# A change to a kernel

A Trainium2 kernel in Tile for eight cores. Each change is traced through the code before it is run; then its result is given, and at the end why.

## The inputs

From the reference program:

~~~python
D_MODEL = 1024
BATCH = 1
SEQ = 1024
DEPTH = 1
MIX_WIDTH = D_MODEL
RET_WIDTH = MIX_WIDTH // 2
RET_HEADS = 4
RET_HEAD_DIM = RET_WIDTH // RET_HEADS
SB_WIDTH = MIX_WIDTH - RET_WIDTH
SB_HEADS = 8
SB_HEAD_DIM = SB_WIDTH // SB_HEADS
IN_PROJ_WIDTH = 4 * RET_WIDTH + 3 * SB_WIDTH
RET_CHUNK = 128
SB_BLOCK = 128
ROPE_BASE = 10000.0
N_EXPERTS = 32
TOP_K = 4
D_FF = D_MODEL
SWIGLU_LIMIT = 7.0
SWIGLU_ALPHA = 1.702
MOE_BLOCK = 128
EPS = 1e-6
kernel_name = "hymba_retention_stickbreaking_moe"
_drawn_inputs = setup_float32
def setup_float32(seed: int = 0) -> dict:
    key = jax.random.key(0)
    ks = jax.random.split(key, 16)
    f32 = jnp.float32
    nrm = lambda k, shape, scale: jax.random.normal(k, shape, f32) * scale
    return {
        "x": nrm(ks[0], (BATCH, SEQ, D_MODEL), 1.0),
        "attn_norm_g": 1.0 + nrm(ks[1], (DEPTH, D_MODEL), 0.02),
        "w_in": nrm(ks[2], (DEPTH, D_MODEL, IN_PROJ_WIDTH), D_MODEL ** -0.5),
        "ret_norm_g": 1.0 + nrm(ks[3], (DEPTH, RET_HEADS, RET_HEAD_DIM), 0.02),
        "sb_q_norm_g": 1.0 + nrm(ks[4], (DEPTH, SB_HEAD_DIM), 0.02),
        "sb_k_norm_g": 1.0 + nrm(ks[5], (DEPTH, SB_HEAD_DIM), 0.02),
        "w_out": nrm(ks[6], (DEPTH, MIX_WIDTH, D_MODEL), MIX_WIDTH ** -0.5),
        "ffn_norm_g": 1.0 + nrm(ks[7], (DEPTH, D_MODEL), 0.02),
        "w_router": nrm(ks[8], (DEPTH, D_MODEL, N_EXPERTS), D_MODEL ** -0.5),
        "b_router": nrm(ks[9], (DEPTH, N_EXPERTS), 0.01),
        "w_gate_up": nrm(ks[10], (DEPTH, N_EXPERTS, D_MODEL, 2 * D_FF), D_MODEL ** -0.5),
        "b_gate_up": nrm(ks[11], (DEPTH, N_EXPERTS, 2 * D_FF), 0.02),
        "w_down": nrm(ks[12], (DEPTH, N_EXPERTS, D_FF, D_MODEL), D_FF ** -0.5),
        "b_down": nrm(ks[13], (DEPTH, N_EXPERTS, D_MODEL), 0.02),
    }
def setup_float32(seed=0):
    import zlib
    import numpy as np
    out = dict(_drawn_inputs(seed))
    spreads = {}
    factors = {'sb_q_norm_g': 3.553,
     'sb_k_norm_g': 3.606,
     'b_gate_up': 5.857,
     'b_down': 6.631,
     'ret_norm_g': 3.289,
     'b_router': 3.039}
    for name, (base, spread) in spreads.items():
        noise = np.random.default_rng([zlib.crc32(name.encode()), seed]).standard_normal(out[name].shape)
        drawn = base * np.exp(spread * noise) if base else spread * noise
        out[name] = __import__('jax').numpy.asarray(drawn.astype(out[name].dtype))
    for name, factor in factors.items():
        out[name] = (out[name] * factor).astype(out[name].dtype)
    return out
def setup_inputs():
    return {k: jnp.asarray(v).astype(jnp.bfloat16) for k, v in setup_float32(0).items()}
~~~

## The kernel

This version passes the check below. Parts that the changes do not touch are left out, as marked.

~~~python
import numpy as np
import concourse.bass as bass
import concourse.tile as tile
from concourse import mybir
from concourse.libnrt import PhysicalAddress
from concourse.replica_groups import get_dma_mask_from_physical, logical_to_physical_core_id
F32 = mybir.dt.float32
BF = mybir.dt.bfloat16
I32 = mybir.dt.int32
AF = mybir.ActivationFunctionType
OP = mybir.AluOpType
AX = mybir.AxisListType
GROUPS = [list(range(8))]
EPS = 1e-6
CAP = 192
NB = 8
D = 1024
def input_shard_spec():
    ax = ("core_a", "core_b", "hbm")
    return {
        "x": (None, ax, None),
        "w_gate_up": (None, ax, None, None),
        "b_gate_up": (None, ax, None),
        "w_down": (None, ax, None, None),
    }
def _consts():
# ... lines 27 to 44 left out
    ones = np.ones((128, 128))
# ... lines 46 to 53 left out
    iota1 = np.tile(np.arange(1, CAP + 1, dtype=np.float32)[None, :], (128, 1)).astype(bf)
# ... lines 55 to 61 left out
def kernel(tc, ins, outs):
    nc = tc.nc
    out = outs[0]
    C = {k: nc.inline_tensor(v, name="c_" + k) for k, v in _consts().items()}
    TT = nc.vector.tensor_tensor
    TS = nc.vector.tensor_scalar
    STT = nc.vector.scalar_tensor_tensor
    ACT = nc.scalar.activation
    MM = nc.tensor.matmul
    GT = nc.gpsimd.tensor_tensor
    PSUM = bass.MemoryType.PSUM
    PC = ((0, 256), (256, 512), (768, 256))
    partial = [nc.dram_tensor(f"partial{h}", [1024 + CAP, w], BF) for h, (_, w) in enumerate(PC)]
    xn_all = nc.dram_tensor("xn_all", [1024, D], BF)
    ET = mybir.EngineType
    def after(ins, dep):
        tc.add_manual_dep(ins.ins, dep.ins.name, mybir.DependencyInfo(mybir.DependencyClass.Sync, mybir.DependencyReason.DATA),
                          reason="order")
    def a2a(outt, inn, pattern, kind="rearrange"):
        with tc.collective(replica_groups=GROUPS, shared_outs=[outt], sems=1) as cc:
            (rv,) = cc.sems
            inc = cc.remote_dma_broadcast_einops(outt, inn, remote_sem=rv, **{kind: pattern})
            cc.wait_inc(rv, inc, acquire=[outt])
    from contextlib import ExitStack
    es = ExitStack()
    with es:
        es.enter_context(tc.manual_schedule(engines={ET.PE, ET.Activation, ET.DVE, ET.SP}))
        nc.scalar.preload_act_table_set("natural_log_exp_and_others")
        cst = es.enter_context(tc.tile_pool(name="cst", bufs=1))
        wgu_p = es.enter_context(tc.tile_pool(name="wgu", bufs=2))
        wd_p = es.enter_context(tc.tile_pool(name="wd", bufs=1))
# ... lines 93 to 96 left out
        ap_ = att.enter_context(tc.tile_pool(name="att", bufs=1))
        x_own = ap_.tile([128, D], BF, name="x_own")
        ld(x_own[:], ins["x"][0])
        g1 = ap_.tile([128, D], BF, name="g1")
        lda(g1[:], ins["attn_norm_g"][0:1, :].to_broadcast([128, D]))
        cb = cst.tile([128, 8, 128], BF, name="cb")
        lda(cb[:], C["cb"][:, :, :])
        ident, nge, rlt, ones, nones, bd, psw, mneg = (cb[:, i, :] for i in range(8))
        epst = cst.tile([128, 1], F32, name="epst")
# ... lines 106 to 108 left out
        w_sb = ap_.tile([128, NB, 576], BF, name="w_sb")
# ... lines 110 to 116 left out
        gcol = cst.tile([128, 2], BF, name="gcol")
        ldg(gcol[0:64, 0:1], ins["sb_q_norm_g"].rearrange("a d -> d a"), allow_slow_non_contiguous=True)
        ldg(gcol[64:128, 0:1], ins["sb_k_norm_g"].rearrange("a d -> d a"), allow_slow_non_contiguous=True)
        gcf = cst.tile([128, 1], F32, name="gcf")
        nc.gpsimd.tensor_scalar(gcf[0:64], gcol[0:64, 0:1], 0.125, None, OP.mult)
        nc.gpsimd.tensor_copy(gcf[64:128], gcol[64:128, 0:1])
        cs = ap_.tile([128, 2, 1024], F32, name="cs")
        intra = ap_.tile([128, 128], F32, name="intra")
        dec = ap_.tile([128, 4], F32, name="dec")
        gr = ap_.tile([128, 64], BF, name="gr")
        xTs = [ap_.tile([128, 512], BF, name=f"xTs{i}") for i in range(2)]
        xT = [ap_.tile([128, 8, 4, 128], BF, name=f"xT{i}") for i in range(2)]
        qkT = ap_.tile([128, 1024], BF, name="qkT")
        kT = ap_.tile([64, 1024], BF, name="kT")
        wk_ctx = tc.tile_pool(name="wk", bufs=2)
        wk = wk_ctx.__enter__()
        ps_ctx = tc.tile_pool(name="ps", bufs=1, space=PSUM)
        ps = ps_ctx.__enter__()
        def bank():
            return ps.tile([128, 512], F32, name="A", bufs=4)
        spb = ap_.tile([128, 36, 128], BF, name="spb")
        junk = spb[:, 0:8, :].rearrange("p a b -> p (a b)")
        s1 = ap_.tile([128, 1], F32, name="s1")
# ... lines 140 to 143 left out
        for i in range(2):
            s = slice(i * 512, (i + 1) * 512)
            STT(xno[:, s], x_own[:, s], s1[:], g1[:, s], OP.mult, OP.mult)
            tp = ps.tile([128, 4, 128], BF, name="A", bufs=4)
            for k in range(4):
                nc.tensor.transpose(tp[:, k, :], xno[:, i * 512 + k * 128:i * 512 + (k + 1) * 128], ident)
            nc.scalar.copy(xTs[i][:], tp[:].rearrange("p k t -> p (k t)"))
        def warm(n, bank_):
            for _ in range(n):
                MM(bank_, ident, cb[:, 0:4, :].rearrange("p a b -> p (a b)"), start=True, stop=True)
        wb = ps.tile([128, 512], F32, name="po")
# ... lines 155 to 161 left out
        probe = cst.tile([1, 4], BF, name="probe")
        m0 = nc.gpsimd.tensor_copy(probe[:], xT[1][0:1, 7, 3, 0:4])
        zt = cst.tile([128, 512], BF, name="zt")
        nc.gpsimd.memset(zt[:], 0.0)
        def zero(h, dep=None):
            w = PC[h][1]
            d_ = ld(partial[h][0:1152, :].rearrange("(p a) c -> p a c", p=128), zt[:, 0:w].unsqueeze(1).to_broadcast([128, 9, w]))
            if dep is not None:
                after(d_, dep)
            ld(partial[h][1152:1024 + CAP, :], zt[0:CAP - 128, 0:w])
# ... lines 172 to 179 left out
        fm = [bank() for _ in range(4)] + [ps.tile([128, 512], F32, name="B", bufs=3)] + [ps.tile([128, 512], F32, name="po")]
        def inproj(i, j):
            t, h = divmod(j, 2)
            m = None
            for k in range(4):
                m = MM(fm[j][:], w_sb[:, i * 4 + k, t * 128:(t + 1) * 128], xT[i][:, 4 * h:4 * h + 4, k, :],
                       start=i == 0 and k == 0, stop=i == 1 and k == 3)
            return m
        sb_tmp = {}
        pr_holder = {}
        def qk_sq(h):
            q2 = wk.tile([128, 512], BF, name="ls")
            ACT(q2[:], fm[h][:], AF.Square)
            sb_tmp[h] = q2
        def qk_norm(h):
            s = slice(h * 512, (h + 1) * 512)
            pst = ps.tile([128, 512], F32, name="B", bufs=3)
            MM(pst[:], bd, sb_tmp[h][:], start=True, stop=True)
            rsd = wk.tile([128, 512], F32, name="le")
            ACT(rsd[:], pst[:], AF.Ln, bias=epst[:], scale=1.0 / 64)
            ACT(rsd[:], rsd[:], AF.Exp, scale=-0.5)
            STT(qkT[:, s], fm[h][:], gcf[:], rsd[:], OP.mult, OP.mult)
        def k_down(h):
            s = slice(h * 512, (h + 1) * 512)
            pk = ps.tile([64, 512], F32, name="B", bufs=3)
            MM(pk[:], cb[:, 0, 64:128], qkT[:, s], start=True, stop=True)
            nc.scalar.copy(kT[:, s], pk[:])
            ab = wk.tile([128, 2, 512], BF, name="ab", bufs=4)
            for i in range(2):
                TT(ab[:, i, :], fm[2 + h][:], cs[:, i, s], OP.mult)
            pr_holder[(0, h)] = ab
# ... lines 211 to 224 left out
        wgus, wds = [], []
        def load_wgu(e, pool, dep=None, n=8):
            wgu = pool.tile([128, 8, 2048], BF, name="wgu")
            src = ins["w_gate_up"][0][e].rearrange("(k p) c -> p k c", p=128)
            for k in range(n):
                d_ = ld(wgu[:, k, :], src[:, k, :])
                if dep is not None and k == 0:
                    after(d_, dep)
            wgus.append(wgu)
        def more_wgu(e, ks, dep=None):
            src = ins["w_gate_up"][0][e].rearrange("(k p) c -> p k c", p=128)
            for i, k in enumerate(ks):
                d_ = ld(wgus[e][:, k, :], src[:, k, :])
                if dep is not None and i == 0:
                    after(d_, dep)
        def load_wd(e, pool, dep=None):
            wd = pool.tile([128, 8, D], BF, name="wd")
            src = ins["w_down"][0][e].rearrange("(k p) c -> p k c", p=128)
            for k in range(0, 8, 2):
                d_ = ld(wd[:, k:k + 2, :], src[:, k:k + 2, :])
                if dep is not None and k == 0:
                    after(d_, dep)
            wds.append(wd)
        wo = ap_.tile([128, 8, D], BF, name="wo")
        for k in range(0, 8, 2):
            ld(wo[:, k:k + 2, :], ins["w_out"][0].rearrange("(k p) d -> p k d", p=128)[:, k:k + 2, :])
        g2 = ap_.tile([128, D], BF, name="g2")
        ld(g2[:], ins["ffn_norm_g"][0:1, :].to_broadcast([128, D]))
        g2c = ap_.tile([128, 8], BF, name="g2c")
        ld(g2c[:], ins["ffn_norm_g"][0].rearrange("(k p) -> p k", p=128), allow_slow_non_contiguous=True)
        wrt = ap_.tile([128, 8, 32], BF, name="wrt")
        ld(wrt[:], ins["w_router"][0].rearrange("(k p) e -> p k e", p=128))
        brt = ap_.tile([128, 32], BF, name="brt")
        ld(brt[:], ins["b_router"][0:1, :].to_broadcast([128, 32]))
        bdn = ap_.tile([32, D], BF, name="bdn")
        ld(bdn[:], ins["b_down"][0])
        identf = cst.tile([128, 128], F32, name="identf")
        ld(identf[:], C["identf"][:, :])
        iota1 = cst.tile([128, CAP], BF, name="iota1")
        ld(iota1[:], C["iota1"][:, :])
        tokv = cst.tile([128, 8, 3], BF, name="tokv")
        ld(tokv[:], C["tokv"][:, :, :])
        padr = cst.tile([128, 2], F32, name="padr")
        ld(padr[:, 0:1], C["padrow"][0:128])
        ld(padr[0:CAP - 128, 1:2], C["padrow"][128:CAP])
        bgu = cst.tile([128, 4, 8, 2], BF, name="bgu")
        for e in range(4):
            ld(bgu[:, e], ins["b_gate_up"][0][e].rearrange("(f p t) -> p f t", p=128, t=2), allow_slow_non_contiguous=True)
        load_wgu(0, wgu_p)
        load_wd(0, wd_p)
        bguf = cst.tile([128, 4, 8, 2], F32, name="bguf")
        nc.gpsimd.tensor_copy(bguf[:], bgu[:])
        wrf = ap_.tile([128, 8, 32], F32, name="wrf")
        GT(wrf[:], wrt[:], g2c[:].unsqueeze(2).to_broadcast([128, 8, 32]), OP.mult)
        ret_send = ap_.tile([128, 8, 66], BF, name="ret_send")
        ret_recv = ap_.tile([128, 8, 66], BF, name="ret_recv")
        sb_send = ap_.tile([128, 8, 64], BF, name="sb_send")
        sb_recv = ap_.tile([128, 8, 64], BF, name="sb_recv")
        rT = [ap_.tile([128, 1024], BF, name=f"rT{t}") for t in range(2)]
        vv = ap_.tile([128, 8, 128], BF, name="vv")
        rg = ap_.tile([128, 8, 64], F32, name="rg")
        slg = ap_.tile([128, 8, 64], F32, name="slg")
        kd = ap_.tile([128, 8, 128], BF, name="kd")
        sc = ap_.tile([128, 8, 128], BF, name="sc")
        st = ap_.tile([128, 8, 64], F32, name="st")
        stb = ap_.tile([128, 8, 64], BF, name="stb")
        rss = ap_.tile([128, 8], F32, name="rss")
        dfr, late = [], []
        def rot_mul(t, h):
            s = slice(h * 512, (h + 1) * 512)
            ab = wk.tile([128, 2, 512], BF, name="ab", bufs=4)
            for i in range(2):
                TT(ab[:, i, :], fm[2 + 2 * t + h][:], cs[:, i, s], OP.mult)
            pr_holder[(t, h)] = ab
        def rot_mm(t, h):
            s = slice(h * 512, (h + 1) * 512)
            ab = pr_holder[(t, h)]
            pb = ps.tile([128, 512], F32, name="B", bufs=3)
            MM(pb[:], ident, ab[:, 0, :], start=True, stop=False)
            MM(pb[:], psw, ab[:, 1, :], start=False, stop=True)
            dfr.append(lambda: nc.scalar.copy(rT[t][:, s], pb[:]))
        def vg(b2):
            pv = ps.tile([128, 2, 192], F32, name="B", bufs=3)
            for bb in range(2):
                b = b2 * 2 + bb
                for k in range(8):
                    MM(pv[:, bb, :], xT[k // 4][:, b, k % 4, :], w_sb[:, k, 384:576], start=k == 0, stop=k == 7)
            b = b2 * 2
            dfr.append(lambda: (nc.vector.tensor_copy(vv[:, b:b + 2, :], pv[:, :, 0:128]),
                                nc.scalar.copy(rg[:, b:b + 2, :], pv[:, :, 128:192])))
        def gate0():
            nc.gpsimd.tensor_scalar(slg[:], rg[:], -1.0, 40.0, OP.mult, OP.min)
        def gate():
            ACT(slg[:], slg[:], AF.Exp)
            ACT(slg[:], slg[:], AF.Ln, bias=1.0)
            ACT(slg[:], slg[:], AF.Exp, scale=-1.0)
            GT(rg[:], rg[:], gr[:].unsqueeze(1).to_broadcast([128, 8, 64]), OP.mult)
            GT(slg[:], slg[:], rg[:], OP.mult)
        def kdt():
            tp = ps.tile([128, 8, 128], BF, name="B", bufs=3)
            for b in range(8):
                nc.tensor.transpose(tp[:, b, :], rT[1][:, b * 128:(b + 1) * 128], ident)
            dfr.append(lambda: ACT(kd[:], tp[:], AF.Copy, scale=dec[:, 1:2]))
        def scores(h):
            pb = ps.tile([128, 4, 128], F32, name="B", bufs=3)
            for i in range(4):
                b = slice((h * 4 + i) * 128, (h * 4 + i + 1) * 128)
                MM(pb[:, i, :], rT[1][:, b], rT[0][:, b], start=True, stop=True)
            dfr.append(lambda: TT(sc[:, h * 4:h * 4 + 4, :], pb[:], intra[:].unsqueeze(1).to_broadcast([128, 4, 128]), OP.mult))
        def kvs():
            pb = ps.tile([128, 8, 64], F32, name="B", bufs=3)
            for b in range(7):
                MM(pb[:, b, :], kd[:, b, :], vv[:, b, 0:64], start=True, stop=True)
            def ev():
                nc.vector.tensor_copy(st[:, 1, :], pb[:, 0, :])
                for b in range(1, 7):
                    STT(st[:, b + 1, :], st[:, b, :], dec[:, 2:3], pb[:, b, :], OP.mult, OP.add)
                nc.gpsimd.tensor_copy(stb[:, 1:8, :], st[:, 1:8, :])
            dfr.append(ev)
        def rout():
            pb = ps.tile([128, 8, 64], F32, name="B", bufs=3)
            for b in range(8):
                MM(pb[:, b, :], sc[:, b, :], vv[:, b, 0:64], start=True, stop=b == 0)
                if b:
                    MM(pb[:, b, :], rT[0][:, b * 128:(b + 1) * 128], stb[:, b, :], start=False, stop=True)
            def ev():
                r2 = cs[:, 1, 0:512].rearrange("p (b f) -> p b f", b=8)
                ACT(r2, pb[:], AF.Square, scale=dec[:, 0:1])
                late.append(lambda: ev2(r2))
            def ev2(r2):
                STT(ret_send[:, :, 0:64], pb[:], dec[:, 0:1], slg[:], OP.mult, OP.mult)
                nc.vector.tensor_reduce(rss[:], r2, AX.X, OP.add)
                nc.gpsimd.tensor_copy(ret_send[:, :, 64], rss[:])
                g_ = GT(ret_send[:, :, 65], rss[:], ret_send[:, :, 64], OP.subtract)
                a2a(ret_recv[:], ret_send[:], "R P S F -> S P R F")
                zero(0, g_)
                zero(2)
# ... lines 362 to 365 left out
        NCH = 9
        zs, les, wws = {}, {}, {}
        def zmm(c):
            z = bank()
            for i in range(4):
                q, k = pairs[c * 4 + i]
                MM(z[:, i * 128:(i + 1) * 128], kT[:, k * 128:(k + 1) * 128], qkT[0:64, q * 128:(q + 1) * 128],
                   start=True, stop=q != k)
                if q == k:
                    MM(z[:, i * 128:(i + 1) * 128], ident, mneg, start=False, stop=True)
            zs[c] = z
        def sb1(c):
            z = zs[c]
            zc = wk.tile([128, 512], F32, name="zc")
            TS(zc[:], z[:], 40.0, None, OP.min)
            le = wk.tile([128, 512], F32, name="le")
            ACT(le[:], zc[:], AF.Exp)
            ACT(le[:], le[:], AF.Ln, bias=1.0)
            les[c] = (le, zc)
        def sb2(c):
            z, (le, zc) = zs[c], les[c]
            TT(spb[:, c * 4:c * 4 + 4, :].rearrange("p a b -> p (a b)"), z[:], le[:], OP.max)
            ls = wk.tile([128, 512], BF, name="ls")
            TT(ls[:], zc[:], le[:], OP.subtract)
            les[c] = ls
        def sb2r(c):
            R = bank()
# ... lines 393 to 408 left out
            def acc(a, b, src):
                MM(R[:, a * 128:b * 128], nones, spb[:, src:src + 1, :].to_broadcast([128, b - a, 128]), start=first[0],
                   stop=False, skip_group_check=True)
                first[0] = False
            for o in old:
                acc(*o)
            MM(R[:], nge, spb[:, c * 4:c * 4 + 4, :], start=first[0], stop=False, skip_group_check=True)
            first[0] = False
            for o in new:
                acc(*o)
            MM(R[:], ident, les[c][:], start=False, stop=True, skip_group_check=True)
            zs[c] = R
            zs[c] = R
        def sb2b(c):
            ww = wk.tile([128, 4, 128], BF, name="ww")
            ACT(ww[:].rearrange("p a b -> p (a b)"), zs[c][:], AF.Exp)
            wws[c] = ww
        def sb3(c):
            for i in range(4):
                q, k = pairs[c * 4 + i]
                if k == q:
                    pr_holder[("po", q)] = True
                MM(pr_holder["po"][:, q, :], wws[c][:, i, :], vv[:, k, 64:128], start=k == q, stop=k == 0)
                if k == 0 and q % 2 == 1:
                    dfr.append(lambda q=q: pr_holder.update(snd=nc.vector.tensor_copy(sb_send[:, q - 1:q + 1, :], pr_holder["po"][:, q - 1:q + 1, :])))
        resid = cst.tile([128, D], F32, name="resid")
        xn = cst.tile([128, D], BF, name="xn")
        Wd = cst.tile([128, 8, 4], F32, name="Wd")
        W4 = cst.tile([128, 8, 4], F32, name="W4")
# ... lines 438 to 443 left out
        def own_norm():
            rsq = ap_.tile([128, 4], F32, name="rsq")
            sv_ = ret_recv[:, :, 64:66].rearrange("p (h t) o -> p h t o", t=2)
            nc.vector.tensor_reduce(rsq[:], sv_, AX.XY, OP.add)
            ACT(rsq[:], rsq[:], AF.Ln, bias=epst[:], scale=1.0 / 128)
            ACT(rsq[:], rsq[:], AF.Exp, scale=-0.5)
            TT(rn.rearrange("p h (t f) -> p h t f", t=2), ret_recv[:, :, 0:64].rearrange("p (h t) f -> p h t f", t=2),
               rsq[:].unsqueeze(2).unsqueeze(3).to_broadcast([128, 4, 2, 64]), OP.mult)
        def own_tr():
            tp = ps.tile([128, 4, 128], BF, name="B", bufs=3)
            for h in range(4):
                nc.tensor.transpose(tp[:, h, :], rn[:, h, :], ident)
            nc.vector.tensor_copy(mixT[:, 0:4, :], tp[:])
        def out2(hs, first, last):
            for n in range(2):
                s = slice(n * 512, (n + 1) * 512)
                for h in hs:
                    MM(p2[n][:], mixT[:, h, :], wo[:, h, s], start=False, stop=last and h == hs[-1])
        zmm(0)
        vg(0)
# ... lines 464 to 471 left out
        for c in range(NCH + 3):
# ... lines 473 to 499 left out
            if c >= 3:
                if c == 3:
                    pr_holder["po"] = ps.tile([128, 8, 64], F32, name="po")
# ... lines 503 to 506 left out
        for n in range(2):
            MM(p2[n][:], ident, x_own[:, n * 512:(n + 1) * 512], start=True, stop=False)
        own_tr()
        out2([0, 1, 2, 3], False, False)
        a2a(sb_recv[:], sb_send[:], "R P S F -> S P R F")
        load_wgu(1, wgu_p, pr_holder["snd"], 6)
        wb = ps.tile([128, 512], F32, name="B", bufs=3)
        warm(8, wb[:])
        tp = ps.tile([128, 4, 128], BF, name="B", bufs=3)
        sbv = sb_recv[:].rearrange("p r f -> p (r f)")
        for h in range(4):
            sbt = nc.tensor.transpose(tp[:, h, :], sbv[:, h * 128:(h + 1) * 128], ident)
        nc.vector.tensor_copy(mixT[:, 4:8, :], tp[:])
        out2([4, 5, 6, 7], False, True)
        x2s = resid
        ss2 = ap_.tile([128, 2], F32, name="ss2")
        b0 = ap_.tile([128, 1], F32, name="b0")
        pT = [ps.tile([128, 4, 128], F32, name="A", bufs=4) for _ in range(2)]
        for n in range(2):
            s = slice(n * 512, (n + 1) * 512)
            nc.scalar.copy(x2s[:, s], p2[n][:])
            ACT(jk, x2s[:, s], AF.Square, accum_out=ss2[:, n:n + 1])
            for k in range(4):
                nc.tensor.transpose(pT[n][:, k, :], x2s[:, (n * 4 + k) * 128:(n * 4 + k + 1) * 128], identf[:])
        TT(xg2[:, 0:512], x2s[:, 0:512], g2[:, 0:512], OP.mult)
        TS(b0[:], ss2[:, 0:1], 1.0 / D, EPS, OP.mult, OP.add)
        nc.vector.tensor_copy(x2T[:, 0:4, :], pT[0][:])
        TT(xg2[:, 512:], x2s[:, 512:], g2[:, 512:], OP.mult)
        nc.scalar.copy(x2T[:, 4:8, :], pT[1][:])
        ssq = ap_.tile([128, 1], F32, name="ssq")
        ACT(ssq[:], ss2[:, 1:2], AF.Ln, bias=b0[:], scale=1.0 / D)
        ACT(ssq[:], ssq[:], AF.Exp, scale=-0.5)
        TS(xn[:, 0:512], xg2[:, 0:512], ssq[:], None, OP.mult)
        ACT(xn[:, 512:], xg2[:, 512:], AF.Copy, scale=ssq[:])
        pl = ps.tile([128, 32], F32, name="B", bufs=3)
        for k in range(8):
            MM(pl[:], x2T[:, k, :], wrf[:, k, :], start=k == 0, stop=k == 7)
        lg = ap_.tile([128, 32], F32, name="lg")
        STT(lg[:], pl[:], ssq[:], brt[:], OP.mult, OP.add)
        t8 = ap_.tile([128, 8], F32, name="t8")
        nc.vector.max(t8[:], lg[:])
        nmx = ap_.tile([128, 1], F32, name="nmx")
        TS(nmx[:], t8[:, 0:1], -1.0, None, OP.mult)
        ee = ap_.tile([128, 32], F32, name="ee")
        ACT(ee[:], lg[:], AF.Exp, bias=nmx[:])
        nc.scalar.preload_act_table(AF.Sigmoid)
        ws = ap_.tile([128, 1], F32, name="ws")
        wdv = Wd[:].rearrange("p a b -> p (a b)")
        STT(wdv, lg[:], t8[:, 3:4], ee[:], OP.is_ge, OP.mult, accum_out=ws[:])
        nc.vector.reciprocal(ws[:], ws[:])
        wdone = TS(wdv, wdv, ws[:], None, OP.mult)
        XC = ((0, 320), (320, 1024))
        xa = [xn_all[:, a:b] for a, b in XC]
        with tc.collective(replica_groups=GROUPS, shared_outs=[W4[:], xn_all[:, :]], sems=3) as cc:
            i1 = cc.remote_dma_broadcast_einops(xa[0], xn[:, 0:320], remote_sem=cc.sems[1], repeat="R p c -> S (R p) c", exact_deps=True)
            i0 = cc.remote_dma_broadcast_einops(W4[:], Wd[:], remote_sem=cc.sems[0], rearrange="R p S a -> S p R a")
# ... lines 563 to 567 left out
        pw = ps.tile([32, 128], F32, name="B", bufs=3)
        nc.tensor.transpose(pw[:], wdv, identf[:])
        WTb = ap_.tile([32, 128], BF, name="WTb")
        nc.scalar.copy(WTb[:], pw[:])
        for n in range(2):
            s = slice(n * 512, (n + 1) * 512)
            MM(p2[n][:], WTb[:], bdn[:, s], start=False, stop=True, skip_group_check=True)
            nc.scalar.copy(resid[:, s], p2[n][:])
        mk = cst.tile([128, 8, 4], BF, name="mk")
        TS(mk[:], W4[:], 0.0, None, OP.is_gt)
        pp = ps.tile([128, 8, 4], F32, name="B", bufs=3)
        MM(pp[:], rlt, mk[:], start=True, stop=False)
        for b in range(7):
            MM(pp[:, b + 1:, :], ones, mk[:, b:b + 1, :].to_broadcast([128, 7 - b, 4]), start=False, stop=b == 6)
        wt = cst.tile([128, 4, 8], F32, name="wt")
        nc.vector.tensor_copy(wt[:], W4[:].rearrange("p b e -> p e b"))
        tw = cst.tile([128, 4, 8, 5], BF, name="tw")
        nc.vector.tensor_copy(tw[:, :, :, 0:3], tokv[:].unsqueeze(1).to_broadcast([128, 4, 8, 3]))
        nc.vector.tensor_copy(tw[:, :, :, 3], wt[:])
        TT(tw[:, :, :, 4], wt[:], tw[:, :, :, 3], OP.subtract)
        pm = cst.tile([128, 8, 4], F32, name="pm")
        STT(pm[:], pp[:], 1.0, mk[:], OP.add, OP.mult)
        ps_ctx.__exit__(None, None, None)
        wk_ctx.__exit__(None, None, None)
        att.close()
        wgu2_p = es.enter_context(tc.tile_pool(name="wgu2", bufs=1))
        wd2_p = es.enter_context(tc.tile_pool(name="wd2", bufs=2))
        with tc.tile_pool(name="mo", bufs=2) as mo, tc.tile_pool(name="mo1", bufs=1) as m1, \
                tc.tile_pool(name="ps3", bufs=1, space=PSUM) as ps:
            pgs = [ps.tile([128, 2, CAP], F32, name=f"pg{i}") for i in range(3)]
            yps = [ps.tile([128, 2, CAP], F32, name=f"yp{i}") for i in range(2)]
            for p in pgs + yps:
                nc.scalar.copy(p[:].rearrange("p a b -> p (a b)"), zt[:, 0:2 * CAP])
            MT = ((0, 128), (128, CAP - 128))
            igs, xgs, full = {}, {}, [False]
            si = m1.tile([128, 4, 2, 5], F32, name="si")
            Ss, gis, igd = {}, {}, {}
            def sbuild(e, bs=range(8)):
                if bs[0] == 0:
                    Ss[e] = mo.tile([128, 8, CAP], BF, name="S", bufs=3)
                S = Ss[e]
                for b in bs:
                    TS(S[:, b, :], iota1[:], pm[:, b, e:e + 1], None, OP.is_equal)
            def idx(e):
                S = Ss[e]
                pi2 = ps.tile([128, 2, 5], F32, name="pi")
                pis_ = [pi2[:, 0, :], pi2[:, 1, :]]
                for t, (o, m) in enumerate(MT):
                    pi = pis_[t]
                    for b in range(8):
                        MM(pi[0:m], S[:, b, o:o + m], tw[:, e, b, :], start=b == 0, stop=b == 7)
                for t, (o, m) in enumerate(MT):
                    ig = m1.tile([128, 1], I32, name=f"ig{e}{t}")
                    with nc.allow_low_precision("integer index"):
                        igd[e] = nc.vector.tensor_reduce(ig[0:m], pis_[t][0:m, 0:2], AX.X, OP.add)
                    igs[2 * e + t] = ig
                for t, (o, m) in enumerate(MT):
                    ig = igs[2 * e + t]
                    nc.scalar.copy(si[0:m, e, t, :], pis_[t][0:m])
                    xg = m1.tile([128, D], BF, name=f"xg{e % 2}{t}")
                    gis[e] = nc.gpsimd.indirect_dma_start(xg[0:m], None, xn_all[:, :], bass.IndirectOffsetOnAxis(ap=ig[0:m, 0:1], axis=0))
                    xgs[2 * e + t] = xg
            sbuild(0)
            sbuild(1, range(4))
            idx(0)
            sbuild(1, range(4, 8))
            def dyn(ap, e):
                return ap if full[0] else ap.shape_from_register(sr[e])
            pcnt = ps.tile([128, 4], F32, name="pi")
            for b in range(8):
                MM(pcnt[:], ones, mk[:, b, :], start=b == 0, stop=b == 7)
            cnt = m1.tile([128, 4], I32, name="cnt")
            TS(cnt[:], pcnt[:], float(CAP), 1.0, OP.min, OP.max)
            mxc = m1.tile([128, 1], F32, name="mxc")
            nc.vector.tensor_reduce(mxc[:], pcnt[:], AX.X, OP.max)
            wb = ps.tile([128, 512], F32, name="pt", bufs=2)
            idx(1)
            warm(6, wb[:])
            sbuild(2)
            sbuild(3)
            more = m1.tile([128, 1], F32, name="more")
            TS(more[:], mxc[:], float(CAP), None, OP.is_gt)
            for r in range(2, -(-1024 // CAP)):
                STT(more[:], mxc[:], float(r * CAP), more[:], OP.is_gt, OP.add)
            morei = m1.tile([128, 1], I32, name="morei")
            nc.vector.tensor_copy(morei[:], more[:])
            wv = m1.tile([128, 4, 2], F32, name="wv")
            fi = m1.tile([128, 4, 2, 2], F32, name="fi")
            isx = m1.tile([128, 4, 2], I32, name="isx")
            def scat_idx(es=slice(0, 4)):
                for t, (o, m) in enumerate(MT):
                    p = slice(0, m)
                    nc.gpsimd.tensor_tensor(wv[p, es, t], si[p, es, t, 3], si[p, es, t, 4], OP.add)
                    nc.gpsimd.tensor_tensor(fi[p, es, t, 0], si[p, es, t, 0], si[p, es, t, 1], OP.add)
                    nc.gpsimd.tensor_scalar(fi[p, es, t, 1], si[p, es, t, 2], -1.0, 1.0, OP.mult, OP.add)
                    nc.gpsimd.tensor_scalar(fi[p, es, t, 1], fi[p, es, t, 1], padr[p, t:t + 1], None, OP.mult)
            def scat_int(es=slice(0, 4)):
                for t, (o, m) in enumerate(MT):
                    nc.vector.tensor_tensor(isx[0:m, es, t], fi[0:m, es, t, 0], fi[0:m, es, t, 1], OP.add)
            nreg = [nc.tensor.value_load(cnt[0:1, e:e + 1], min_val=1, max_val=CAP) for e in range(4)]
            sr = [nc.tensor.shape_register(e) for e in range(4)]
            xgT, hT, ybuf, ys = {}, {}, {}, {}
            npg = [0]
            lastsc = []
            def XT(e):
                xgT[e] = mo.tile([128, 8, CAP], BF, name="xgT")
                for t, (o, m) in enumerate(MT):
                    pt = ps.tile([128, 8, 128], BF, name="pt", bufs=2)
                    for k in range(8):
                        nc.tensor.transpose(pt[:, k, 0:m], xgs[2 * e + t][0:m, k * 128:(k + 1) * 128], ident[0:m, 0:m])
                    if t == 0:
                        nc.vector.tensor_copy(xgT[e][:, :, o:o + m], pt[:, :, 0:m])
                    else:
                        nc.scalar.copy(xgT[e][:, :, o:o + m], pt[:, :, 0:m])
                if not full[0]:
                    nc.tensor.move_shape([sr[e]], [[(1, nreg[e])]])
                hT[e] = mo.tile([128, 8, CAP], BF, name="hT")
            def GU(e, f2, fine=False):
                ga = mo.tile([128, 2, CAP], BF, name="ga", bufs=3)
                up = mo.tile([128, 2, CAP], BF, name="up", bufs=2)
                sg = mo.tile([128, 2, CAP], BF, name="sg", bufs=2)
                for i in range(2):
                    f = f2 * 2 + i
                    pg = pgs[npg[0] % 3]
                    npg[0] += 1
                    wv_ = wgus[e][:, :, f * 256:(f + 1) * 256].rearrange("p k (c t) -> p k c t", t=2)
                    for t in range(2):
                        for k in range(8):
                            MM(dyn(pg[:, t, :], e), wv_[:, k, :, t], dyn(xgT[e][:, k, :], e),
                               start=k == 0, stop=k == 7)
                    TS(ga[:, i, :], pg[:, 0, :], bguf[:, e, f, 0:1], 7.0, OP.add, OP.min)
                    ACT(up[:, i, :], pg[:, 1, :], AF.Identity, bias=bguf[:, e, f, 1:2])
                    if fine or i == 1:
                        j = slice(i, i + 1) if fine else slice(0, 2)
                        ACT(sg[:, j], ga[:, j], AF.Sigmoid, scale=1.702)
                        TS(up[:, j], up[:, j], -7.0, 7.0, OP.max, OP.min)
                        STT(ga[:, j], up[:, j], 1.0, ga[:, j], OP.add, OP.mult)
                        TT(hT[e][:, 2 * f2 + j.start:2 * f2 + j.stop, :], ga[:, j], sg[:, j], OP.mult)
            def DN(e, h, d2s=(0, 1), split=8):
                if d2s[0] == 0:
                    ybuf[(e, h)] = mo.tile([128, 4, CAP], BF, name="yTs", bufs=3)
                yTs = ybuf[(e, h)]
                for fs in (range(split), range(split, 8)):
                    for d2 in d2s:
                        yp = yps[d2]
                        for i in range(2):
                            c0 = h * 512 + (d2 * 2 + i) * 128
                            for f in fs:
                                MM(dyn(yp[:, i, :], e), wds[e][:, f, c0:c0 + 128], dyn(hT[e][:, f, :], e),
                                   start=f == 0 and (split == 8 or i == 0), stop=f == 7, skip_group_check=split < 8)
                        if 7 in fs:
                            nc.scalar.copy(yTs[:, 2 * d2:2 * d2 + 2, :], yp[:])
            def YT(e, d0, nd, ps_):
                if d0 == 0:
                    ys[e] = mo.tile([128, 2, D], BF, name="y")
                y = ys[e]
                pt = ps.tile([128, 2, 4, 128], BF, name="pt", bufs=2)
                for t, (o, m) in enumerate(MT):
                    for d in range(nd):
                        h, dd = divmod(d0 + d, 4)
                        nc.tensor.transpose(pt[0:m, t, d, :], ybuf[(e, h)][:, dd, o:o + m], ident)
                cs_ = slice(d0 * 128, (d0 + nd) * 128)
                TS(y[:, 0, cs_], pt[:, 0, 0:nd].rearrange("p a b -> p (a b)"), wv[:, e, 0:1], None, OP.mult)
                m = MT[1][1]
                ACT(y[0:m, 1, cs_], pt[0:m, 1, 0:nd].rearrange("p a b -> p (a b)"), AF.Copy, scale=wv[0:m, e, 1:2])
                for p in ps_:
                    c0, w = PC[p]
                    sc_ = []
                    for t, (o, m) in enumerate(MT):
                        sc_.append(nc.gpsimd.indirect_dma_start(partial[p][:, :], bass.IndirectOffsetOnAxis(ap=isx[0:m, e, t:t + 1], axis=0),
                                                                y[0:m, t, c0:c0 + w], None, compute_op=OP.add))
                    tc.declare_no_dep(sc_[1].ins, sc_[0].ins, reason="one expert's slots go to distinct rows")
                    for x in sc_[:1]:
                        if lastsc and not full[0]:
                            tc.add_manual_dep(x.ins, lastsc[0].ins.name, mybir.DependencyInfo(mybir.DependencyClass.NoSync, mybir.DependencyReason.SCHED_ONLY),
                                              reason="order of the scatters")
                        if not full[0]:
                            lastsc[:] = [sc_[1]]
            more_wgu(1, [7], igd[1])
            load_wd(1, wd2_p)
            load_wgu(2, wgu2_p)
            load_wd(2, wd2_p)
            load_wgu(3, wgu_p)
            load_wd(3, wd_p)
            XT(0)
            GU(0, 0)
            idx(2)
            GU(0, 1)
            idx(3)
            scat_idx()
            GU(0, 2)
            for e in range(2):
                XT(e + 1)
                GU(e, 3)
                GU(e + 1, 0)
                DN(e, 0)
                if e == 0:
                    scat_int()
                DN(e, 1, (0,))
                YT(e, 0, 4, (0,))
                DN(e, 1, (1,))
                GU(e + 1, 1)
                YT(e, 4, 4, (1, 2))
                GU(e + 1, 2)
            tb = wgu_p.tile([128, 8, 2048], BF, name="wgu")
            sl_ = [tb[:, :, q * 256:q * 256 + 256] for q in range(4)]
            ag_ = [tb[:, :, 1024 + q * 256:1280 + q * 256] for q in range(4)]
            rem_ = [a[:, 1:8, :] for a in ag_]
            GU(2, 3)
            XT(3)
            DN(2, 0, split=6)
            DN(2, 1)
            YT(2, 0, 4, (0,))
            GU(3, 0)
            YT(2, 4, 4, (1, 2))
            GU(3, 1)
            GU(3, 2)
            GU(3, 3, fine=True)
            DN(3, 0, split=7)
            YT(3, 0, 2, (0,))
            DN(3, 1, (0,))
            DN(3, 1, (1,))
            YT(3, 2, 4, (1,))
            YT(3, 6, 2, (2,))
            nmore = nc.values_load(morei[0:1, 0:1], min_val=0, max_val=-(-1024 // CAP) - 1)
            full[0] = True
            with tc.If(nmore > 0):
                with tc.For_i(0, nmore, 1):
                    TS(pm[:], pm[:], float(-CAP), None, OP.add)
                    for e in range(4):
                        sbuild(e)
                        idx(e)
                        scat_idx(slice(e, e + 1))
                        scat_int(slice(e, e + 1))
                        load_wgu(e, wgu2_p)
                        wgus[e] = wgus.pop()
                        load_wd(e, wd2_p)
                        wds[e] = wds.pop()
                        XT(e)
                        for f2 in range(4):
                            GU(e, f2)
                        DN(e, 0)
                        YT(e, 0, 4, (0,))
                        DN(e, 1)
                        YT(e, 4, 4, (1, 2))
            QC = [(q * 256, 256) for q in range(4)]
            qsrc = [partial[0][0:1024, :], partial[1][0:1024, 0:256], partial[1][0:1024, 256:512], partial[2][0:1024, :]]
            wb = ps.tile([128, 512], F32, name="pi")
            warm(12, wb[:])
            ov = out[0].rearrange("(r p) c -> p r c", p=128)
            def to_rank0(cc, ps_, early=False):
                for arm in tc.SwitchCoreId([ET.Pool, ET.SP]):
                    r = arm.logical % 8
                    phys = [logical_to_physical_core_id(arm.logical - r + q, arm.node_id_4) for q in range(8)]
                    mask = get_dma_mask_from_physical(phys[r], phys[0])
                    for p in ps_:
                        o, w = QC[p]
                        sem = cc.sems[4 + p]
                        if r == 0:
                            cc.wait_inc(sem, sum(get_dma_mask_from_physical(phys[q], phys[0]).bit_count() for q in range(1, 8)), acquire=[rem_[p]])
                            ld(ov[:, :, o:o + w], ag_[p])
                        else:
                            pa = PhysicalAddress.from_phys(phys[0], node_id=arm.node_id_4)
                            cc.remote_dma(ag_[p][:, r, :], ag_[p][:, 0, :], remote_sem=sem, pid=pa.pnc,
# ... lines 832 to 835 left out
            with tc.collective(replica_groups=GROUPS, shared_outs=sl_ + rem_, sems=10) as cc:
                def send(p):
                    return cc.remote_dma_broadcast_einops(sl_[p], qsrc[p], remote_sem=cc.sems[p], rearrange="R (S p) c -> S p R c",
                                                           local_sem=cc.sems[9])
                def total(p, inc):
                    o, w = QC[p]
                    cc.wait_inc(cc.sems[p], inc, acquire=[sl_[p]])
                    pf = ps.tile([128, 512], F32, name="pt", bufs=2)
                    for r in range(8):
                        MM(pf[:, 0:w], ident, sl_[p][:, r, :], start=r == 0, stop=r == 7)
                    TT(ag_[p][:, 0, :], pf[:, 0:w], resid[:, o:o + w], OP.add)
                incs = [send(0)]
                tc.add_manual_dep(cc.last_trigger.ins, lastsc[0].ins.name, mybir.DependencyInfo(mybir.DependencyClass.NoSync, mybir.DependencyReason.SCHED_ONLY),
# ... lines 849 to 851 left out
                wb = ps.tile([128, 512], F32, name="pi")
                warm(8, wb[:])
                incs.append(send(2))
                to_rank0(cc, [0], True)
# ... lines 856 to 861 left out
~~~

## The check

Each version is built for the chip and then run in the instruction-level simulator with its race detector on. The run must end, and the outputs must be finite and agree with the reference within bounds. A version can fail by a data race, a semaphore race, a deadlock, NaN or inf, wrong values, a read of memory that it has not written, or a refusal by the build. The simulator fills memory that was never written with NaN and refuses most reads of bytes that still belong to an earlier tile. Tile gives a tile its slot at its first write; tiles of one tag take their slots in the order in which the code first writes them, while other ready work may be reordered; a deadlock over slots is found when the kernel is built.

## Change 1, to the kernel above

~~~diff
--- before.py
+++ after.py
@@ -599,15 +599,18 @@
             for p in pgs + yps:
                 nc.scalar.copy(p[:].rearrange("p a b -> p (a b)"), zt[:, 0:2 * CAP])
             MT = ((0, 128), (128, CAP - 128))
-            igs, xgs, full = {}, {}, [False]
+            igs, xgs, full, fwt = {}, {}, [False], {}
             si = m1.tile([128, 4, 2, 5], F32, name="si")
             Ss, gis, igd = {}, {}, {}
             def sbuild(e, bs=range(8)):
                 if bs[0] == 0:
-                    Ss[e] = mo.tile([128, 8, CAP], BF, name="S", bufs=3)
+                    if full[0]:
+                        Ss[e] = mo.tile([128, 2, D], BF, name="y")[:].rearrange("p a b -> p (a b)")[:, 0:8 * CAP].rearrange("p (b c) -> p b c", b=8)
+                    else:
+                        Ss[e] = mo.tile([128, 8, CAP], BF, name="S", bufs=3)
                 S = Ss[e]
                 for b in bs:
-                    TS(S[:, b, :], iota1[:], pm[:, b, e:e + 1], None, OP.is_equal)
+                    TS(S[:, b, :], iota1[:], (pmf if full[0] else pm)[:, b, e:e + 1], None, OP.is_equal)
             def idx(e):
                 S = Ss[e]
                 pi2 = ps.tile([128, 2, 5], F32, name="pi")
@@ -627,30 +630,6 @@
                     xg = m1.tile([128, D], BF, name=f"xg{e % 2}{t}")
                     gis[e] = nc.gpsimd.indirect_dma_start(xg[0:m], None, xn_all[:, :], bass.IndirectOffsetOnAxis(ap=ig[0:m, 0:1], axis=0))
                     xgs[2 * e + t] = xg
-            sbuild(0)
-            sbuild(1, range(4))
-            idx(0)
-            sbuild(1, range(4, 8))
-            def dyn(ap, e):
-                return ap if full[0] else ap.shape_from_register(sr[e])
-            pcnt = ps.tile([128, 4], F32, name="pi")
-            for b in range(8):
-                MM(pcnt[:], ones, mk[:, b, :], start=b == 0, stop=b == 7)
-            cnt = m1.tile([128, 4], I32, name="cnt")
-            TS(cnt[:], pcnt[:], float(CAP), 1.0, OP.min, OP.max)
-            mxc = m1.tile([128, 1], F32, name="mxc")
-            nc.vector.tensor_reduce(mxc[:], pcnt[:], AX.X, OP.max)
-            wb = ps.tile([128, 512], F32, name="pt", bufs=2)
-            idx(1)
-            warm(6, wb[:])
-            sbuild(2)
-            sbuild(3)
-            more = m1.tile([128, 1], F32, name="more")
-            TS(more[:], mxc[:], float(CAP), None, OP.is_gt)
-            for r in range(2, -(-1024 // CAP)):
-                STT(more[:], mxc[:], float(r * CAP), more[:], OP.is_gt, OP.add)
-            morei = m1.tile([128, 1], I32, name="morei")
-            nc.vector.tensor_copy(morei[:], more[:])
             wv = m1.tile([128, 4, 2], F32, name="wv")
             fi = m1.tile([128, 4, 2, 2], F32, name="fi")
             isx = m1.tile([128, 4, 2], I32, name="isx")
@@ -664,8 +643,6 @@
             def scat_int(es=slice(0, 4)):
                 for t, (o, m) in enumerate(MT):
                     nc.vector.tensor_tensor(isx[0:m, es, t], fi[0:m, es, t, 0], fi[0:m, es, t, 1], OP.add)
-            nreg = [nc.tensor.value_load(cnt[0:1, e:e + 1], min_val=1, max_val=CAP) for e in range(4)]
-            sr = [nc.tensor.shape_register(e) for e in range(4)]
             xgT, hT, ybuf, ys = {}, {}, {}, {}
             npg = [0]
             lastsc = []
@@ -690,7 +667,7 @@
                     f = f2 * 2 + i
                     pg = pgs[npg[0] % 3]
                     npg[0] += 1
-                    wv_ = wgus[e][:, :, f * 256:(f + 1) * 256].rearrange("p k (c t) -> p k c t", t=2)
+                    wv_ = (fwt['gu'] if full[0] else wgus[e])[:, :, f * 256:(f + 1) * 256].rearrange("p k (c t) -> p k c t", t=2)
                     for t in range(2):
                         for k in range(8):
                             MM(dyn(pg[:, t, :], e), wv_[:, k, :, t], dyn(xgT[e][:, k, :], e),
@@ -707,13 +684,14 @@
                 if d2s[0] == 0:
                     ybuf[(e, h)] = mo.tile([128, 4, CAP], BF, name="yTs", bufs=3)
                 yTs = ybuf[(e, h)]
+                wd = fwt["d"] if full[0] else wds[e]
                 for fs in (range(split), range(split, 8)):
                     for d2 in d2s:
                         yp = yps[d2]
                         for i in range(2):
                             c0 = h * 512 + (d2 * 2 + i) * 128
                             for f in fs:
-                                MM(dyn(yp[:, i, :], e), wds[e][:, f, c0:c0 + 128], dyn(hT[e][:, f, :], e),
+                                MM(dyn(yp[:, i, :], e), wd[:, f, c0:c0 + 128], dyn(hT[e][:, f, :], e),
                                    start=f == 0 and (split == 8 or i == 0), stop=f == 7, skip_group_check=split < 8)
                         if 7 in fs:
                             nc.scalar.copy(yTs[:, 2 * d2:2 * d2 + 2, :], yp[:])
@@ -743,6 +721,52 @@
                                               reason="order of the scatters")
                         if not full[0]:
                             lastsc[:] = [sc_[1]]
+            def dyn(ap, e):
+                return ap if full[0] else ap.shape_from_register(sr[e])
+            pcnt = ps.tile([128, 4], F32, name="pi")
+            for b in range(8):
+                MM(pcnt[:], ones, mk[:, b, :], start=b == 0, stop=b == 7)
+            sbuild(0, range(4))
+            mxi = m1.tile([128, 1], I32, name="mxi")
+            nc.vector.tensor_reduce(mxi[:], pcnt[:], AX.X, OP.max)
+            sbuild(0, range(4, 8))
+            cnt = m1.tile([128, 4], I32, name="cnt")
+            TS(cnt[:], pcnt[:], float(CAP), 1.0, OP.min, OP.max)
+            mx = nc.values_load(mxi[0:1, 0:1], min_val=0, max_val=1024)
+            S_first = Ss[0]
+            with tc.If(mx > CAP):
+                full[0] = True
+                pmf = m1.tile([128, 8, 4], F32, name="pmf")
+                nc.vector.tensor_copy(pmf[:], pm[:])
+                with tc.For_i(0, (mx + (CAP - 1)) // CAP - 1, 1):
+                    TS(pmf[:], pmf[:], float(-CAP), None, OP.add)
+                    for e in range(4):
+                        sbuild(e)
+                        idx(e)
+                        scat_idx(slice(e, e + 1))
+                        scat_int(slice(e, e + 1))
+                        load_wgu(e, wgu2_p)
+                        fwt["gu"] = wgus.pop()
+                        load_wd(e, wd2_p)
+                        fwt["d"] = wds.pop()
+                        XT(e)
+                        for f2 in range(4):
+                            GU(e, f2)
+                        DN(e, 0)
+                        YT(e, 0, 4, (0,))
+                        DN(e, 1)
+                        YT(e, 4, 4, (1, 2))
+                full[0] = False
+            Ss[0] = S_first
+            idx(0)
+            sbuild(1)
+            wb = ps.tile([128, 512], F32, name="pt", bufs=2)
+            idx(1)
+            warm(6, wb[:])
+            sbuild(2)
+            sbuild(3)
+            nreg = [nc.tensor.value_load(cnt[0:1, e:e + 1], min_val=1, max_val=CAP) for e in range(4)]
+            sr = [nc.tensor.shape_register(e) for e in range(4)]
             more_wgu(1, [7], igd[1])
             load_wd(1, wd2_p)
             load_wgu(2, wgu2_p)
@@ -789,27 +813,6 @@
             DN(3, 1, (1,))
             YT(3, 2, 4, (1,))
             YT(3, 6, 2, (2,))
-            nmore = nc.values_load(morei[0:1, 0:1], min_val=0, max_val=-(-1024 // CAP) - 1)
-            full[0] = True
-            with tc.If(nmore > 0):
-                with tc.For_i(0, nmore, 1):
-                    TS(pm[:], pm[:], float(-CAP), None, OP.add)
-                    for e in range(4):
-                        sbuild(e)
-                        idx(e)
-                        scat_idx(slice(e, e + 1))
-                        scat_int(slice(e, e + 1))
-                        load_wgu(e, wgu2_p)
-                        wgus[e] = wgus.pop()
-                        load_wd(e, wd2_p)
-                        wds[e] = wds.pop()
-                        XT(e)
-                        for f2 in range(4):
-                            GU(e, f2)
-                        DN(e, 0)
-                        YT(e, 0, 4, (0,))
-                        DN(e, 1)
-                        YT(e, 4, 4, (1, 2))
             QC = [(q * 256, 256) for q in range(4)]
             qsrc = [partial[0][0:1024, :], partial[1][0:1024, 0:256], partial[1][0:1024, 256:512], partial[2][0:1024, :]]
             wb = ps.tile([128, 512], F32, name="pi")
~~~

### Trace

1. The diff in order.
 - `fwt` is a new dict.
 - `sbuild` in full mode takes S from tag `y` of `mo` and compares with `pmf`.
 - The early block (sbuild, idx, pcnt, `mxc`, `more`, `morei`, `nreg`, `sr`) leaves its place.
 - `GU` and `DN` take weights from `fwt` in full mode.
 - After `YT`, the block returns with `mxi` (I32), `mx`, an If and a For_i holding the overflow body, then `Ss[0] = S_first`, idx(0), sbuild(1) and so on, then `nreg` and `sr`.
 - The overflow block at the end is removed.

2. Do the Python names resolve? `dyn`, `sr`, `nreg` and `pmf` are closure names, needed only when called. The first call is `sbuild(0, range(4))` with `full[0]` False, so `(pmf if full[0] else pm)` never evaluates `pmf`. Inside the If, `full[0] = True` and `pmf` is assigned before any full-mode sbuild. `dyn` returns `ap` in full mode, so `sr` is not read there, and `XT` guards `move_shape` with `if not full[0]`. `sr` and `nreg` exist before `XT(0)` on the main path. All are defined in time.

3. Does the host state survive the trace of the overflow body? Before the If, `wgus` holds experts 0 and 1, and `wds` holds expert 0. Each pass does `load_wgu(e, wgu2_p)`, which appends, then `fwt["gu"] = wgus.pop()`, which takes that same tile off. After four passes the lengths are again 2 and 1, so `load_wd(1, ...)` lands at index 1 and `load_wgu(2, ...)` at index 2.
 `Ss[1..3]` are rebuilt by sbuild(1), (2) and (3); `Ss[0]` is restored from `S_first`. `igd[1]`, used by `more_wgu(1, [7], igd[1])`, is written again by the main idx(1) before that line, so the dependency does not name an instruction inside the If. `xgs`, `igs`, `xgT`, `hT`, `ybuf` and `ys` are all reassigned before their main-path reads. `npg[0]` moves by 4*4*2 = 32, so the main path starts with pgs[2]. Every bank of `pgs` was filled by the copies from `zt`, so the unwritten columns stay finite whatever the start. `lastsc` is untouched in full mode.

4. S in tag `y`: [128, 2, 1024] BF flattened is 2048 elements; 0:8*192 = 1536 fits and splits into 8 by 192. `S[:, b, :]` and `S[:, b, o:o+m]` index an access pattern with dim 0 the partitions, as the SBUF page requires. Slots: `y` has two. For e=0, S takes one; its readers are the idx(0) matmuls. YT(0) takes the other. For e=1, S takes the first, already drained; YT(1) follows YT(0)'s scatters. For e=3 it is the same pattern. No holder waits for a later allocation, so no slot cycle arises. On the main path YT(0) is the first user after the If.

5. Tag `S`, three slots, main path: S0 is written before the If, S1 at sbuild(1), S2 at sbuild(2), S3 needs S0 released. S0's readers are the matmuls of idx(0), which stand before sbuild(3) on PE and wait for DVE writes that come earlier. This closes.

6. Tag `pi`, one PSUM bank: pcnt is read by the `mxi` reduce and the `cnt` TS, both before the If; then idx in the loop, then main idx(0), idx(1). Banks: 3 pg + 2 yp + 1 pi + 2 pt = 8, as before. DVE order is sbuild(0, 0:4), reduce, sbuild(0, 4:8), TS to `cnt`; each waits only on earlier work. `warm` uses `pt`, unread and later reused.

7. Is the trip count right? mx = 192: If not taken. mx = 193: (193+191)//192 - 1 = 1. mx = 384: 575//192 - 1 = 1. mx = 385: 576//192 - 1 = 2. mx = 1024: 1215//192 - 1 = 5, equal to the old maximum. Each trip subtracts 192 from `pmf`, so trip j selects slots 192j+1 to 192j+192. `pm` itself is not altered, so the later sbuild(1), (2) and (3) see first-round numbers. Moving extra rounds first only changes the order of additions into `partial`.

8. Is `partial` zeroed and ordered? `zero(0, g_)` and `zero(2)` precede in program order; the place for `partial[1]` is left out. The scatters read and write `partial[p][:, :]`, a tracked tensor, so the accesses are ordered whether they sit in the If or after it. The DMA page warns that an accumulate next to another access of the same bytes loses updates; within one expert the slots go to distinct rows, and across experts only a same-queue hint is given on top of the tracked dependency. `declare_no_dep` covers only the pair of one expert.

9. Shared scratch: `wv`, `fi`, `isx` and `si` are written for column e in the body, and rewritten wholly by main idx, `scat_idx()` and `scat_int()` before YT(0). If the If is skipped, no main read relies on a write inside it: `cnt` is written before, `wv` by `scat_idx()`, `isx` by `scat_int()` before `YT(0, 0, 4, (0,))`.

10. Operands of the new reduce: `nc.vector.tensor_reduce(mxi[:], pcnt[:], AX.X, OP.max)` reads one PSUM input along the free dim and writes I32 to SBUF. VectorE may read PSUM and computes in fp32; counts up to 1024 are exact. Would the builder object to the I32 output? The integer reduce in `idx` sits under `nc.allow_low_precision("integer index")`, but that one is `OP.add`; this one is a maximum, which accumulates no rounding. The Trainium skill does not say how the builder draws that line, so this remains a residual risk without a printed line against it.

11. The register expression `(mx + (CAP - 1)) // CAP - 1` divides by 192, not a power of two. Expressions on loaded values are lowered to register operations; no printed line shows a division by such a constant. Residual risk again.

12. First use of `wgu2` and `wd2` now sits in the If, on space freed by `att.close()`. The main loads after it must still wait for the attention tiles' readers when the branch is skipped. `load_wd(1, wd2_p)` follows in program order, and all those readers (`p2` matmuls, `xn`, `lg` work) precede; Tile tracks accesses across a block that is one discrete unit. DVE and PE finished most of that work before `mx` could be loaded, since pcnt depends on `mk` from `W4`.

13. Extra space: `pmf` is 128 bytes per partition and `mxi` 4, against `mxc`, `more` and `morei` removed; growth is small. The deciding total cannot be formed.

14. Weighing: no certain fault appears on the printed lines. With about 128 tokens expected per expert, the branch is probably skipped, so the main path decides, and its data flow is unchanged apart from order. The riskiest new access is the I32 max reduce feeding `mx`; it is closed by being a maximum of exact counts. A build refusal there, or at the division, is the leading alternative. The forecast is a pass.

Verdict before the run: it passes the check (chance of passing: 72 in 100).

### Result

The version passed the check.

## Why change 1 passed

A near version read memory that it had not written, or went out of bounds:

~~~text
concourse.bass_interp.WorkerFailure: Worker process crashed during simulation: 1 (exit code 1), 2 (exit code 1), 3 (exit code 1), 4 (exit code 1), 5 (exit code 1), 6 (exit code 1), 7 (exit code 1), 8 (exit code 1)
Worker 1 raised RuntimeError: Attempt to read data for sbuf tensor y_1024 (id: 127) accessed memory that's potentially conflicting with
- bdn_296 (line 259, id: 38)
(The other workers' errors are in this exception's `raised`, and on stderr.)
~~~

From that version to this one:

~~~diff
--- before.py
+++ after.py
@@ -734,4 +734,5 @@
             TS(cnt[:], pcnt[:], float(CAP), 1.0, OP.min, OP.max)
             mx = nc.values_load(mxi[0:1, 0:1], min_val=0, max_val=1024)
+            S_first = Ss[0]
             with tc.If(mx > CAP):
                 full[0] = True
@@ -757,4 +758,5 @@
                         YT(e, 4, 4, (1, 2))
                 full[0] = False
+            Ss[0] = S_first
             idx(0)
             sbuild(1)
~~~

The place most easily broken is the Python dict `Ss`. Tracing the body of `with tc.If(mx > CAP):` always runs `sbuild(e)` for e = 0 to 3, whether or not the chip later takes the branch. In full mode that rebinds `Ss[0]` to a view of a `y` tile, which only instructions inside the branch write. The main `idx(0)` after the join must read the tile that `sbuild(0, range(4))` and `sbuild(0, range(4, 8))` wrote. `S_first = Ss[0]` and `Ss[0] = S_first` keep it so; experts 1 to 3 need no saving, because `sbuild(1)`, `sbuild(2)` and `sbuild(3)` bind them again.

The near version lacks just these two lines. Its `idx(0)` took `S = Ss[0]`, the branch's `y` tile. The message says that a read of `y_1024` met bytes potentially conflicting with `bdn_296`, a tile of the closed attention pool. Likely the branch was skipped on that core, so nothing had written `y`, and the reader was `idx(0)`; the message names no instruction.

The rule comes from the code and the stated check: a name bound while a conditional body is traced stays bound after it, and the simulator refuses most reads of bytes that still belong to an earlier tile.

The trace in hindsight. Step 3 decided it: "`Ss[0]` is restored from `S_first`" closes the risk that the near run shows. It does not say what would be read otherwise, and step 14 names the I32 maximum as riskiest instead.

Recounted: 4*4*2 = 32, 32 mod 3 = 2, trips 1, 1, 2 and 5, eight banks, `pmf` 128 bytes. 

The pass settles that the build accepts the I32 reduce of step 10 and the division of step 11. It does not show that the overflow loop ran; that the branch was skipped is likely. Steps 10 and 11 left builder behaviour open; step 8 leaned on the left-out zeroing of `partial[1]`.

To carry over. When a body that rebinds Python-side tile tables is moved under a runtime If ahead of the main path, check for each table entry read afterwards that it is restored or rebuilt outside the branch.
